# A change to a kernel

A Trainium2 kernel in raw Bass. Each change is traced through the code before it is run; then its result is given, and at the end why.

## The inputs

From the reference program:

~~~python
D_MODEL = 1024
BATCH = 1
SEQ = 512
DEPTH = 2
DEC_BATCH = 8
DEC_SEQ = 8
PAST_LEN = 4096
PAGE_SIZE = 128
N_A_LAYERS = (DEPTH + 1) // 2
N_C_LAYERS = DEPTH // 2
A_HEADS = 4
A_DK = 128
A_DV = 128
A_CONV = 4
A_CHUNK = 64
A_QK = A_HEADS * A_DK
A_V = A_HEADS * A_DV
A_CONV_CH = 2 * A_QK + A_V
B_GROUPS = 4
B_GW = 128
B_WINDOWS = (2, 4, 8, 16)
B_HIST = max(B_WINDOWS) - 1
B_WIDTH = B_GROUPS * B_GW
EVEN_IN = A_CONV_CH + A_V + 2 * A_HEADS + B_WIDTH
EVEN_MIX = A_V + B_WIDTH
C_WIDTH = D_MODEL
C_HEADS = 4
C_HW = C_WIDTH // C_HEADS
C_CONV = 4
C_GATE = 8.0
ODD_IN = 2 * C_WIDTH
N_EXPERTS = 16
N_GROUPS = 4
EPG = N_EXPERTS // N_GROUPS
TOP_GROUPS = 1
TOP_K = 2
D_EXPERT = 512
ALPHA = (2 * DEPTH) ** 0.25
BETA_INIT = (8 * DEPTH) ** -0.25
LN_EPS = 1e-5
RMS_EPS = 1e-6
F32 = jnp.float32
kernel_name = 'hybrid_deltanet_pool_rglru_moe_step'
~~~

The reference program's inputs, by name, type and shape:

~~~text
x_prompt: float32 [1, 512, 1024]
x_sample: float32 [8, 8, 1024]
state_delta: float32 [1, 8, 4, 128, 128]
state_delta_conv: float32 [1, 8, 3, 1536]
state_pool: float32 [1, 8, 15, 512]
state_lru: float32 [1, 8, 1024]
state_lru_conv: float32 [1, 8, 3, 1024]
ab_w_in: float32 [1, 1024, 2568]
a_conv_w: float32 [1, 4, 1536]
a_log_decay: float32 [1, 4]
a_dt_bias: float32 [1, 4]
a_norm_w: float32 [1, 128]
b_w_group: float32 [1, 4, 128, 128]
b_scale: float32 [1, 512]
ab_w_out: float32 [1, 1024, 1024]
c_w_in: float32 [1, 1024, 2048]
c_conv_w: float32 [1, 4, 1024]
c_conv_b: float32 [1, 1024]
c_w_r: float32 [1, 4, 256, 256]
c_b_r: float32 [1, 1024]
c_w_i: float32 [1, 4, 256, 256]
c_b_i: float32 [1, 1024]
c_lambda: float32 [1, 1024]
c_w_out: float32 [1, 1024, 1024]
ln_mix_g: float32 [2, 1024]
ln_mix_b: float32 [2, 1024]
ln_ffn_g: float32 [2, 1024]
ln_ffn_b: float32 [2, 1024]
router_w: float32 [1024, 16]
router_bias: float32 [16]
moe_w_gate: float32 [2, 16, 1024, 512]
moe_w_up: float32 [2, 16, 1024, 512]
moe_w_down: float32 [2, 16, 512, 1024]
~~~

## The kernel

This version passes the check below. Parts that the changes do not touch are left out, as marked.

~~~python
import concourse.bass as bass
from concourse import mybir
F32 = mybir.dt.float32
I32 = mybir.dt.int32
ALU = mybir.AluOpType
ACT = mybir.ActivationFunctionType
AX = mybir.AxisListType
P = 128
D = 1024
KD = D // P
TP, NS, LS = 512, 8, 8
TS = NS * LS
T = TP + TS
NT = 5
ROWS = [P] * (TP // P) + [TS]
NCHUNK = 12
NH = 4
# ... lines 18 to 28 left out
EXT_P, EXT_S = CONV - 1 + TP, CONV - 1 + LS
EXT = EXT_P + NS * EXT_S
UEP, UES = HIST + TP, HIST + LS
# ... lines 32 to 41 stand in the diff
        return instruction.then_inc(self.sem, 1)
    def wait(self, engine, n, name):
        engine.wait_ge(self.sem, self.at(n, name))
def hybrid_trunk(nc, x_prompt, x_sample, state_delta, state_delta_conv, state_pool, state_lru, state_lru_conv,
# ... lines 46 to 52 left out
    ctx = ExitStack()
    with ctx:
        def sb(name, shape, dt=F32):
# ... lines 56 to 63 stand in the diff
        X = sb("X", [P, NT, D])
        XT = sb("XT", [P, KD, T])
        LNP = sb("LNP", [P, 2, 2, D])
        work = sb("work", [P, WORK])
        ident = sb("ident", [P, P])
        ones = sb("ones", [P, P])
        m_strict_bd = sb("m_strict_bd", [P, P])
        m_strict_off = sb("m_strict_off", [P, P])
        m_strict_s = sb("m_strict_s", [TS, TS])
        m_incl = sb("m_incl", [P, P])
        m_incl_s = sb("m_incl_s", [TS, TS])
# ... lines 75 to 85 left out
        par = sb("par", [P, 88])
        COL = sb("COL", [P, NT, 68])
# ... lines 88 to 100 left out
        bank = [ctx.enter_context(nc.psum_tensor(f"bank{i}", [P, 512], F32)) for i in range(8)]
        def heads_of(b, n=P, m=P):
            return bank[b][:, :].rearrange("p (h c) -> p h c", h=4)[0:n, :, 0:m]
# ... lines 104 to 114 left out
        QKV = view(8192, (NCHUNK, T))
        Z = view(15104, (NH, T))
        U = view(17408, (NH, UE))
        gB = view(20252, (NH, T))
        INV = view(22556, (8, T))
        SS = view(22556, (NS * NH, P))
# ... lines 121 to 129 left out
        POOLED = view(32699, (NH, T))
        chistT = view(31277, (NCHUNK, 24))
# ... lines 132 to 139 stand in the diff
        tails = view(35003, (27, NCHUNK))
        utail = view(30125, (NH, NS * HIST))
# ... lines 142 to 145 left out
        XC = view(16896, (KD, T))
        R_ = view(21504, (KD, T))
        GI = view(26112, (KD, T))
# ... lines 149 to 156 left out
        lru_last = work[:, 33937:33937 + 72]
# ... lines 158 to 172 left out
        class Own:
            def __init__(self, engine, s):
                self.engine, self.s, self.n = engine, s, 0
# ... lines 176 to 185 left out
        ss_in, wg_in, wo_in, wri_in, hist1_in = sem("ss_in"), sem("wg_in"), sem("wo_in"), sem("wri_in"), sem("hist1_in")
# ... lines 187 to 193 left out
        sq_done, ssq_ps, inv_done, tail_done = sem("sq_done"), sem("ssq_ps"), sem("inv_done"), sem("tail_done")
# ... lines 195 to 197 left out
        gained = sem("gained")
        utail_done = sem("utail_done")
# ... lines 200 to 210 stand in the diff
                      [f"s{h}" for h in range(NH)])
        e_act = steps("sample_act", ["vb", "dbd", "dt", "eg", "pt0", "pt1", "nw", "ut"])
        e_pool = steps("sample_pool", ["max", "min", "bd", "incl", "qd"] + [f"ub{h}" for h in range(NH)])
        s_zeroed = sem("s_zeroed")
        rms_sq, rms_ps, rms_eps, rms_root, rms_inv = sem("rms_sq"), sem("rms_ps"), sem("rms_eps"), sem("rms_root"), sem("rms_inv")
        rmsb_ps, rmsb_out, mix_a, group_ps, mix_b = sem("rmsb_ps"), sem("rmsb_out"), sem("mix_a"), sem("group_ps"), sem("mix_b")
        out_ps = sem("out_ps")
# ... lines 218 to 233 left out
        ov = [{n: sem(f"ov{l}_{n}") for n in ("pe", "act", "dve", "w", "xg", "stored")} for l in range(2)]
# ... lines 235 to 240 left out
        lru_gate_ps, lru_gates_done = sem("lru_gate_ps"), sem("lru_gates_done")
        lru_hist_ps, lru_hist_out, lru_par = sem("lru_hist_ps"), sem("lru_hist_out"), sem("lru_par")
        proj1_ps, proj1_out, conv1_done, tail1_done = sem("proj1_ps"), sem("proj1_out"), sem("conv1_done"), sem("tail1_done")
        lru_a, lru_a2, lru_t, lru_w, lru_root, lru_x, lru_h, ext1_zeroed = (
            sem(f"lru_{n}") for n in ("a", "a2", "t", "w", "root", "x", "h", "ext_zeroed"))
        st1_ps, st1_out = sem("st1_ps"), sem("st1_out")
        def tile_cols(t):
            return slice(P * t, P * t + ROWS[t])
# ... lines 249 to 265 left out
        def _(sp):
# ... lines 267 to 303 left out
            def overflow(l):
                s = ov[l]
                sp.wait_ge(pos_ready, l + 1)
                most = sp.value_load(over_i[0:1, 0:1], min_val=0, max_val=T)
# ... lines 308 to 354 left out
            cols = [256 * i for i in range(6)] + [2056, 2312] + [1536, 1792]
# ... lines 356 to 399 left out
        def _(pe):
            mm, tr = nc.tensor.matmul, nc.tensor.transpose
# ... lines 402 to 427 left out
            def delta_prompt(b):
                cols = tile_cols(b)
# ... lines 430 to 502 left out
            def delta_samples():
                b, n = NT - 1, TS
                cols = tile_cols(b)
# ... lines 506 to 574 left out
            def mixer0():
# ... lines 576 to 592 left out
                for c in range(NPROJ):
# ... lines 594 to 603 left out
                    if 11 <= c < 15:
# ... lines 605 to 610 left out
                        mm(bank[5][:, 0:TS], sel_gc[:, h, :], RT[0:68, TP:T], start=True, stop=True).then_inc(gcb_ps, 1)
# ... lines 612 to 618 left out
                pe.wait_ge(tail_done, NCHUNK)
# ... lines 620 to 629 left out
                pe.wait_ge(silu_done, NCHUNK)
# ... lines 631 to 641 left out
                e_dve.wait(pe, 0, "s3")
                for g in range(NH):
# ... lines 644 to 646 left out
                    mm(bank[3][:, 0:TS], WG[:, g, :], POOLED[:, g, TP:T], start=True, stop=True).then_inc(group_ps, 1)
                pe.wait_ge(rms_inv, 1)
                for h in range(NH):
                    if h >= 2:
                        pe.wait_ge(rmsb_out, h - 1)
                    bb = (4, 0)[h % 2]
# ... lines 653 to 658 stand in the diff
                        pe.wait_ge(norm_sum, 2 * l * NT + t - 1)
                    for half in range(2):
                        for k in range(KD):
                            last = mm(bank[2 * (t % 2) + half][0:ROWS[t], :], XT[:, k, tile_cols(t)],
                                      WO0[:, k, 512 * half:512 * half + 512], start=(k == 0), stop=(k == KD - 1))
                    last.then_inc(out_ps, 1)
            def logits(l, tiles):
                n = 1 + 2 * l
                for t in tiles:
                    pe.wait_ge(xt_lo, n * NT + t + 1)
                    pe.wait_ge(xt_hi, n * NT + t + 1)
                    for k in range(KD):
                        last = mm(bank[2][0:ROWS[t], NE * t:NE * t + NE], XT[:, k, tile_cols(t)], rw[:, k, :],
                                  start=(k == 0), stop=(k == KD - 1))
# ... lines 673 to 683 stand in the diff
                pe.wait_ge(router_in, 32)
                pe.wait_ge(norm_sum, 2 * l * NT + most)
                logits(l, range(most))
                to_channels(n, (most,))
                logits(l, (most,)).then_inc(logits_ps, 1)
# ... lines 689 to 726 left out
            def experts(l):
                base = NE * l
                def step(i, v):
# ... lines 730 to 750 left out
            def overflow(l):
                s = ov[l]
                most = pe.value_load(over_i[0:1, 0:1], min_val=0, max_val=T)
# ... lines 754 to 782 left out
            def mixer1():
# ... lines 784 to 791 left out
                tr(bank[2][:, 0:64], par_rows1[0:64, :], ident[0:64, 0:64]).then_inc(lru_hist_ps, 1)
# ... lines 793 to 799 left out
                for m in range(KD):
                    for n in range(2):
# ... lines 802 to 804 left out
                        b0 = (4, 0, 2, 6)[j % 4]
                        for k in range(2):
                            w = WRI[:, n, 2 * (m // 2) + k, P * (m % 2):P * (m % 2) + P]
                            x = XC[:, 2 * (m // 2) + k, :]
                            mm(bank[b0][:, :], w, x[:, 0:TP], start=(k == 0), stop=(k == 1))
                            last = mm(bank[b0 + 1][:, 0:TS], w, x[:, TP:T], start=(k == 0), stop=(k == 1))
                        last.then_inc(lru_gate_ps, 1)
                pe.wait_ge(lru_gates_done, 16)
                pe.wait_ge(tail1_done, KD)
                for g in range(2):
# ... lines 815 to 822 stand in the diff
                out_and_route(l)
                experts(l)
# ... lines 825 to 828 left out
        def _(act):
            def copy(out, in_, scale=1.0):
                return nc.scalar.activation(out, in_, ACT.Copy, scale=scale)
            def to_channels(n, tiles=range(NT)):
                for t in tiles:
                    act.wait_ge(xt_ps, n * NT + t + 1)
                    copy(XT[:, 4:8, tile_cols(t)], heads_of(TILE_BANK(t) + 1, P, ROWS[t])).then_inc(xt_hi, 1)
            def gates():
                act.wait_ge(consts_ready, 1)
                act.wait_ge(ab_ps, 1)
                nc.scalar.activation(RT[0:4, 0:TP], bank[4][0:4, :], ACT.Sigmoid).then_inc(gate_act, 1)
                nc.scalar.activation(RT[0:4, TP:T], bank[5][0:4, 0:TS], ACT.Sigmoid).then_inc(gate_act, 1)
                act.wait_ge(gates_in, 32)
                nc.scalar.activation(gpar[32:36, 1:2], gpar[32:36, 1:2], ACT.Exp).then_inc(gate_act, 1)
                act.wait_ge(gate_dve, 1)
# ... lines 844 to 862 stand in the diff
                d_act.end(copy(nwT, heads_of(6), -1.0), b, "nw")
                d_pe.wait(act, b, "o")
                d_act.end(copy(QKV[:, 8:12, tile_cols(b)], heads_of(1)), b, "o")
            def delta_samples():
                b, n = NT - 1, TS
                e_pe.wait(act, 0, "vtr")
# ... lines 869 to 871 left out
                e_pool.wait(act, 0, "max")
                e_act.end(nc.scalar.activation(dmx[0:n, :, 0:n], dmx[0:n, :, 0:n], ACT.Exp, scale=-1.0), 0, "dbd")
                e_pool.wait(act, 0, "min")
                e_act.end(nc.scalar.activation(dmn[0:n, :, 0:n], dmn[0:n, :, 0:n], ACT.Exp), 0, "dt")
                e_act.end(nc.scalar.activation(egB[:, :, 0:n], gB[:, :, tile_cols(b)], ACT.Exp), 0, "eg")
                for r in range(2):
                    e_pe.wait(act, 0, "pt" if r == 0 else "pt1")
                    e_act.end(copy((PTa, PTb)[r][0:n, :, 0:n], heads_of(4 if r == 0 else 6, n, n)), 0, f"pt{r}")
                e_pe.wait(act, 0, "nw")
                e_act.end(copy(nwT[:, :, 0:n], heads_of(6, P, n), -1.0), 0, "nw")
                e_pe.wait(act, 0, "ut")
                e_act.end(copy(Yo[:, :, 0:n], heads_of(0)[:, :, 0:n]), 0, "ut")
            def mixer0():
                gates()
                for c in range(NPROJ):
                    pb, sbk = bank[c % 3], bank[(3, 6, 7)[c % 3]]
                    act.wait_ge(proj_ps, c + 1)
                    if c < NCHUNK:
                        if c >= 3:
                            act.wait_ge(conv_done, c - 2)
                            act.wait_ge(tail_done, c - 2)
# ... lines 893 to 896 left out
                    elif c < 16:
                        g = c - NCHUNK
                        copy(U[:, g, HIST:UEP], pb[:, :])
                        copy(U[:, g, UEP:UE].rearrange("p (s l) -> p s l", s=NS)[:, :, HIST:],
                             sbk[:, 0:TS].rearrange("p (s l) -> p s l", s=NS)).then_inc(proj_out, 1)
                    else:
                        nc.scalar.activation(Z[:, c - 16, 0:TP], pb[:, :], ACT.Silu)
                        nc.scalar.activation(Z[:, c - 16, TP:T], sbk[:, 0:TS], ACT.Silu).then_inc(proj_out, 1)
                    if 1 <= c <= NCHUNK:
                        n = c - 1
                        act.wait_ge(conv_done, n + 1)
                        nc.scalar.activation(QKV[:, n, :], CV[:, n % 2, :], ACT.Silu).then_inc(silu_done, 1)
                        if n < 8:
# ... lines 910 to 912 left out
                            nc.scalar.activation(SQ[:, n % 2, :], QKV[:, n, :], ACT.Square).then_inc(sq_done, 1)
                    if 11 <= c < 15:
# ... lines 915 to 917 left out
                        copy(gB[:, h, TP:T], bank[5][:, 0:TS]).then_inc(gcb_out, 1)
# ... lines 919 to 925 left out
                nc.scalar.activation(ecol[:, :, :], COL[:, :, 32:36], ACT.Exp).then_inc(egl_done, 1)
                nc.scalar.activation(kdc[:, :, :], COL[:, :, 64:68], ACT.Exp).then_inc(egl_done, 1)
                nc.scalar.activation(egl[:, :, 0:4], gB[:, :, 0:TP].rearrange("p h (c l) -> p h c l", l=P)[:, :, :, P - 1],
# ... lines 929 to 934 stand in the diff
                e_dve.wait(act, 0, "o")
                nc.scalar.activation(gB, QKV[:, 8:12, :], ACT.Square).then_inc(rms_sq, 1)
                for g in range(NH):
                    act.wait_ge(group_ps, g + 1)
                    sc = par[:, 48 + g:49 + g]
                    copy(XT[:, NH + g, 0:TP], bank[2][:, :], sc)
                    copy(XT[:, NH + g, TP:T], bank[3][:, 0:TS], sc).then_inc(mix_b, 1)
                act.wait_ge(rms_eps, 1)
                nc.scalar.activation(gB[0:NH, 0, :], gB[0:NH, 0, :], ACT.Sqrt).then_inc(rms_root, 1)
            def norm(q):
# ... lines 945 to 948 left out
                def root(t):
                    act.wait_ge(norm_stats, q * NT + t + 1)
                    r = ROWS[t]
                    nc.scalar.activation(lnw[0:r, t, 14:15], lnw[0:r, t, 13:14], ACT.Sqrt).then_inc(norm_root, 1)
                def scaled(t):
                    act.wait_ge(norm_coef, q * NT + t + 1)
                    r = ROWS[t]
                    nc.scalar.activation(X[0:r, t, :], X[0:r, t, :], ACT.Identity, bias=lnw[0:r, t, 15:16],
                                         scale=lnw[0:r, t, 14:15]).then_inc(norm_scaled, 1)
# ... lines 958 to 981 left out
            def experts(l):
# ... lines 983 to 990 left out
                def result(pairs, u, g, e):
                    act.wait_ge(y0_ps, g + 1)
                    at_least(act, y_stored[u], arrivals(l, pairs - 1))
                    copy(YO[u][:, 0:512], bank[7][:, :]).then_inc(y0_out, 1)
                    act.wait_ge(y0_out, g + 1)
                    act.wait_ge(y1_out, g + 1)
                    act.dma_start(y_view(l)[0, :, bass.ds(e, 1), :].rearrange("s o d -> s (o d)"), YO[u])\
                       .then_inc(y_stored[u], 16)
                def step(i, v):
# ... lines 1000 to 1015 left out
            def overflow(l):
                s = ov[l]
                act.wait_ge(pos_ready, l + 1)
                most = act.value_load(over_i[0:1, 0:1], min_val=0, max_val=T)
                with act.If(most > P):
                    for u in range(2):
                        act.wait_ge(y_stored[u], arrivals(l, 8))
                    with act.Fori(1, BLOCKS) as b:
                        with act.Fori(0, NE) as e:
# ... lines 1025 to 1028 left out
                            copy(HT, heads_of(7)).then_inc(s["act"], 1)
                            ov_wait(act, l, n, "y_ps")
                            copy(YO[0][:, 0:512], bank[7][:, :]).then_inc(s["act"], 1)
# ... lines 1032 to 1036 left out
            def mixer1():
                act.wait_ge(lru_par, 1)
                nc.scalar.activation(par[:, 80:88], par[:, 80:88], ACT.Exp).then_inc(lru_par, 1)
                act.wait_ge(lru_par, 2)
                nc.scalar.activation(par[:, 80:88], par[:, 80:88], ACT.Ln, bias=ones[:, 0:1]).then_inc(lru_par, 1)
                for c in range(16):
                    pb, sbk = bank[c % 3], bank[(3, 6, 7)[c % 3]]
                    act.wait_ge(proj1_ps, c + 1)
                    if c < KD:
                        nc.scalar.activation(YB[:, c, 0:TP], pb[:, :], ACT.Gelu_apprx_tanh)
                        nc.scalar.activation(YB[:, c, TP:T], sbk[:, 0:TS], ACT.Gelu_apprx_tanh).then_inc(proj1_out, 1)
                    else:
                        m = c - KD
                        if m >= 3:
                            act.wait_ge(conv1_done, m - 2)
                            act.wait_ge(tail1_done, m - 2)
                        buf = EXT1[m % 3]
# ... lines 1054 to 1079 stand in the diff
                norm(2 * l)
                route(l)
                experts(l)
# ... lines 1083 to 1087 left out
        def _(dve):
            mine = Own(dve, own["dve"])
            V = nc.vector
            def to_channels(n, tiles=range(NT)):
                for t in tiles:
                    dve.wait_ge(xt_ps, n * NT + t + 1)
                    V.tensor_copy(XT[:, 0:4, tile_cols(t)], heads_of(TILE_BANK(t), P, ROWS[t])).then_inc(xt_lo, 1)
# ... lines 1095 to 1118 left out
            def conv(c, buf, hist, out, taps, bias):
                mine(V.tensor_copy(ext_samples(buf)[:, :, 0:CONV - 1], hist.rearrange("p (s j) -> p s j", s=NS)))
                mine.settle()
                for j in range(CONV):
# ... lines 1123 to 1131 left out
                        if j < CONV - 1:
                            mine(last)
# ... lines 1134 to 1144 stand in the diff
                        last = V.tensor_scalar(to[:, h, :], heads_of(0)[:, h, :], by[:, b, h:h + 1], None, ALU.mult)
                    d_dve.end(last, b, name)
                d_pe.wait(dve, b, "gram")
                for name, to, mask, ready in (("p0", Pa, Dbd, "bd"), ("off", Noff, Doff, "off")):
                    d_pool.wait(dve, b, ready)
                    for h in range(NH):
                        last = V.scalar_tensor_tensor(to[:, h, :], heads_of(2)[:, h, :], COL[:, b, h:h + 1],
                                                      mask[:, h, :], ALU.mult, ALU.mult)
                    d_dve.end(last, b, name)
                d_pe.wait(dve, b, "qk")
                d_pool.wait(dve, b, "incl")
                d_dve.end(V.tensor_tensor(aT, heads_of(3), DTm, ALU.mult), b, "a")
                d_act.wait(dve, b, "pt0")
                d_dve.end(V.tensor_tensor(TT, PTa, ident[:, :].unsqueeze(1).broadcast_to([P, NH, P]), ALU.add), b, "tt0")
                for r in range(1, 6):
                    d_pe.wait(dve, b, f"p{r}")
                    d_dve.end(V.tensor_copy((Pa, Pb)[r % 2], heads_of(5)), b, f"p{r}")
# ... lines 1162 to 1167 stand in the diff
                d_dve.wait(dve, b, "tt5")
                d_dve.end(V.tensor_tensor(TT, TT, heads_of(7), ALU.add), b, "tt6")
                d_pe.wait(dve, b, "un")
                d_dve.end(V.tensor_copy(un, heads_of(0)), b, "un")
                d_pe.wait(dve, b, "sn")
                if b:
                    d_dve.wait(dve, b - 1, "s")
                for h in range(NH):
                    last = V.scalar_tensor_tensor(SP_[:, h, :], SP_[:, h, :], egl[:, h, b:b + 1], heads_of(2)[:, h, :],
                                                  ALU.mult, ALU.add)
                d_dve.end(last, b, "s")
            def delta_samples():
                b, n = NT - 1, TS
                cols = tile_cols(b)
# ... lines 1182 to 1185 left out
                e_pe.wait(dve, 0, "ktr")
# ... lines 1187 to 1191 left out
                e_pe.wait(dve, 0, "gram")
                e_pool.wait(dve, 0, "bd")
# ... lines 1194 to 1197 left out
                e_pe.wait(dve, 0, "qk")
                e_pool.wait(dve, 0, "incl")
                e_dve.end(V.tensor_tensor(aT[0:n, :, 0:n], heads_of(3, n, n), DTm[0:n, :, 0:n], ALU.mult), 0, "a")
                e_act.wait(dve, 0, "pt0")
                tt = TT[0:n, :, 0:n]
                e_dve.end(V.tensor_tensor(tt, PTa[0:n, :, 0:n], ident[0:n, 0:n].unsqueeze(1).broadcast_to([n, NH, n]),
                                          ALU.add), 0, "tt0")
                for r in (1, 2):
                    e_pe.wait(dve, 0, f"p{r}")
# ... lines 1207 to 1211 left out
                e_dve.end(V.tensor_copy(un[0:n, :, :], heads_of(4, n)), 0, "un")
# ... lines 1213 to 1216 left out
                for h in range(NH):
                    e_pe.wait(dve, 0, f"sn{h}")
                    for s in range(NS):
                        st = SS[:, NH * s + h, :]
# ... lines 1221 to 1223 left out
            def mixer0():
# ... lines 1225 to 1235 left out
                V.tensor_copy(par[:, 0:53], bank[2][:, 0:53]).then_inc(hist_out, 1)
                gates()
                dve.wait_ge(hist_out, 3)
                for c in range(NCHUNK):
# ... lines 1240 to 1242 left out
                    conv(c, EXTB[c % 3], chistT[:, c, :], CV[:, c % 2, :], NCHUNK, None).then_inc(conv_done, 1)
# ... lines 1244 to 1251 left out
                dve.wait_ge(silu_done, NCHUNK)
# ... lines 1253 to 1257 left out
                V.tensor_copy(COL[0:TS, 4, :], bank[4][0:TS, 272:340]).then_inc(col_out, 1)
                for g, w in enumerate(WINDOWS):
# ... lines 1260 to 1267 left out
                    V.tensor_tensor(POOLED[:, g, 0:w], POOLED[:, g, 0:w], u[:, HIST:HIST + w], ALU.subtract)\
# ... lines 1269 to 1271 left out
                V.tensor_copy(rows_out[0:120, 512:1024], bank[5][0:120, :])
                V.tensor_copy(rows_out[0:108, 1024:1408], bank[6][0:108, 0:384]).then_inc(strow_out, 1)
# ... lines 1274 to 1279 stand in the diff
                delta_samples()
                dve.wait_ge(rms_ps, 1)
                V.tensor_scalar(gB[0:NH, 0, 0:TP], bank[6][0:NH, :], RMS_EPS, None, ALU.add)
                V.tensor_scalar(gB[0:NH, 0, TP:T], bank[7][0:NH, 0:TS], RMS_EPS, None, ALU.add).then_inc(rms_eps, 1)
                dve.wait_ge(rms_root, 1)
                V.reciprocal(gB[0:NH, 0, :], gB[0:NH, 0, :]).then_inc(rms_inv, 1)
                for h in range(NH):
                    dve.wait_ge(rmsb_ps, h + 1)
                    bb, o = (4, 0)[h % 2], QKV[:, 8 + h, :]
                    V.scalar_tensor_tensor(XT[:, h, 0:TP], o[:, 0:TP], par[:, 52:53], bank[bb][:, :], ALU.mult, ALU.mult)
                    V.scalar_tensor_tensor(XT[:, h, TP:T], o[:, TP:T], par[:, 52:53], bank[bb + 1][:, 0:TS], ALU.mult,
                                           ALU.mult).then_inc(rmsb_out, 1)
            def norm(q):
                l = q // 2
                def stats(t):
                    r, n = ROWS[t], q * NT + t
                    x, w = X[0:r, t, :], lnw[0:r, t, :]
                    if q % 2 == 0:
                        dve.wait_ge(out_ps, l * NT + t + 1)
# ... lines 1299 to 1323 left out
                def finish(t):
                    r = ROWS[t]
                    gain, bias = LNP[0:r, q % 2, 0, :], LNP[0:r, q % 2, 1, :]
# ... lines 1327 to 1425 left out
            def experts(l):
# ... lines 1427 to 1436 left out
                def result(pairs, u, g):
                    dve.wait_ge(y1_ps, g + 1)
                    at_least(dve, y_stored[u], arrivals(l, pairs - 1))
                    V.tensor_copy(YO[u][:, 512:1024], bank[6][:, :]).then_inc(y1_out, 1)
                def step(i, v):
# ... lines 1442 to 1457 left out
            def overflow(l):
                s = ov[l]
                dve.wait_ge(pos_ready, l + 1)
                most = dve.value_load(over_i[0:1, 0:1], min_val=0, max_val=T)
# ... lines 1462 to 1473 left out
            def mixer1():
# ... lines 1475 to 1479 left out
                V.tensor_copy(par[:, 0:64], bank[2][:, 0:64]).then_inc(lru_hist_out, 1)
# ... lines 1481 to 1491 left out
                for m in range(KD):
                    dve.wait_ge(proj1_out, KD + m + 1)
# ... lines 1494 to 1505 stand in the diff
                    mine(V.tensor_tensor(bt, R_[:, m, :], bt, ALU.mult))
                    mine(V.tensor_tensor(lru_init[:, m, :], samples(a)[:, :, 0], lstateT[:, m, :], ALU.mult))
# ... lines 1508 to 1511 left out
                    mine(V.tensor_tensor_scan(h, a, bt, 0.0, ALU.mult, ALU.add))
                    mine.settle()
# ... lines 1514 to 1519 stand in the diff
                dve.wait_ge(st1_ps, 2)
                V.tensor_copy(rows_out[0:72, 256:384], bank[5][0:72, 0:128]).then_inc(st1_out, 1)
# ... lines 1522 to 1532 left out
        def _(pool):
            mine = Own(pool, own["pool"])
            G = nc.gpsimd
# ... lines 1536 to 1541 left out
            def constants():
# ... lines 1543 to 1580 left out
                G.tensor_copy(inv_cnt[:, :], iota_i[:, :]).then_inc(consts_ready, 1)
            def tail(ready, n, buf, to, c, done):
                pool.wait_ge(ready, n)
                G.tensor_copy(to[:, 0:3, c], buf[:, TP:TP + 3])
                G.tensor_copy(to[:, 3:27, c].rearrange("p (s j) -> p s j", s=NS), ext_samples(buf)[:, :, LS:LS + 3])\
# ... lines 1586 to 1593 stand in the diff
                st.end(G.tensor_scalar(cut(dmn), cut(dif), 0.0, None, ALU.min), i, "min")
                ac.wait(pool, i, "dbd")
                st.end(G.tensor_tensor(cut(Dbd), cut(dmx), spread(strict, n), ALU.mult), i, "bd")
                if off is not None:
# ... lines 1598 to 1603 stand in the diff
                st.end(G.tensor_tensor(to, QKV[:, 0:4, cols], egB[:, :, 0:n], ALU.mult), i, "qd")
            def mixer0():
                for n, src in enumerate((a_dt_bias, a_log_decay)):
                    pool.dma_start(gpar[32:36, n:n + 1], src.rearrange("o h -> h o")).then_inc(gates_in, 16)
                for c in range(NCHUNK):
                    tail(proj_out, c + 1, EXTB[c % 3], tails, c, tail_done)
                pool.wait_ge(conv_done, NCHUNK)
                for g in range(NH):
                    pool.wait_ge(proj_out, NCHUNK + g + 1)
# ... lines 1613 to 1628 left out
                for h in range(NH):
                    G.tensor_tensor(QKV[:, 4 + h, :], QKV[:, 4 + h, :], INV[:, 4 + h, :], ALU.mult).then_inc(k_scaled, 1)
# ... lines 1631 to 1639 stand in the diff
                        e_pe.wait(pool, 0, f"sn{h - 1}")
                    e_pool.end(G.tensor_tensor(UB[0:TS, :, :], un[0:TS, h, :].unsqueeze(1).broadcast_to([TS, NS, P]),
                                               own_sample[:, :].unsqueeze(2).broadcast_to([TS, NS, P]), ALU.mult),
                               0, f"ub{h}")
                for h in range(NH):
                    pool.wait_ge(rmsb_out, h + 1)
                    G.tensor_tensor(XT[:, h, :], XT[:, h, :], Z[:, h, :], ALU.mult).then_inc(mix_a, 1)
            def select_and_bias(l):
# ... lines 1648 to 1662 left out
                for t in range(NT - 1):
                    pool.wait_ge(gained, l * (NT - 1) + t + 1)
                    G.tensor_tensor(X[:, t, :], X[:, t, :], LNP[:, 1, 1, :], ALU.add).then_inc(norm_done, 1)
# ... lines 1666 to 1705 left out
            def mixer1():
                for buf in EXT1:
                    last = G.memset(buf[:, 0:CONV - 1], 0.0)
# ... lines 1709 to 1725 stand in the diff
                experts(l)
                select_and_bias(l)
# ... lines 1728 to 1752 left out
~~~

## The check

Each version is built for the chip and then run in the instruction-level simulator with its race detector on. The run must end, and the outputs must be finite and agree with the reference within bounds. A version can fail by a data race, a semaphore race, a deadlock, NaN or inf, wrong values, a read of memory that it has not written, or a refusal by the build. The simulator fills memory that was never written with NaN and refuses most reads of bytes that still belong to an earlier tile.

## Change 1, to the kernel above

~~~diff
--- before.py
+++ after.py
@@ -32,10 +32,14 @@
 UE = UEP + NS * UES
 WORK = 35340
 class Steps:
-    def __init__(self, sem, names):
-        self.sem, self.names, self.made = sem, names, 0
+    def __init__(self, sem, names, rounds=1, ahead=()):
+        self.sem, self.made = sem, 0
+        order = [(0, name) for name in names if name in ahead]
+        for n in range(rounds):
+            order += [(n + 1 if name in ahead else n, name) for name in names if name not in ahead or n + 1 < rounds]
+        self.count = {step: i + 1 for i, step in enumerate(order)}
     def at(self, n, name):
-        return n * len(self.names) + self.names.index(name) + 1
+        return self.count[n, name]
     def end(self, instruction, n, name):
         self.made += 1
         assert self.made == self.at(n, name), (self.made, n, name)
@@ -56,8 +60,8 @@
             return ctx.enter_context(nc.sbuf_tensor(name, shape, dt))
         def sem(name):
             return ctx.enter_context(nc.semaphore(name))
-        def steps(name, names):
-            return Steps(sem(name), names)
+        def steps(name, names, rounds=1, ahead=()):
+            return Steps(sem(name), names, rounds, ahead)
         x_rows = [nc.dram_tensor(f"x_rows{l}", [T, D], F32).ap() for l in range(2)]
         slot_list = [nc.dram_tensor(f"slot_list{l}", [SLOTS, 1], I32).ap() for l in range(2)]
         y_rows = [nc.dram_tensor(f"y_rows{l}", [SLOTS, D], F32).ap() for l in range(2)]
@@ -132,8 +136,9 @@
         RT, RA, RB, keep = (work[:, 15104 + T * i:15104 + T * i + T] for i in range(4))
         slot = [view(512 * s, (NH, P)) for s in range(16)] + \
                [view(27164 + 512 * s, (NH, P)) for s in range(8)]
-        (kbg, kd, vb, dif, dmx, dmn, Dbd, Doff, DTm, aT, Pa, Pb, PTa, PTb, TT, Noff,
-         TB, Yo, nwT, un, egB, SP_, UB0, UB1) = slot
+        kbg, kd, vb, Pa, Pb, PTa, PTb, aT, TT, Noff, TB, Yo, nwT, un = slot[0:14]
+        dif, dmx, Dbd, egB, _, SP_ = slot[16:22]
+        dmn, DTm, Doff = dif, dif, dmx
         UB = view(27164 + 512 * 6, (NS, P))
         WO0 = view(0, (KD, D))
         WG = view(31277, (NH, P))
@@ -200,11 +205,14 @@
         strow_ps, strow_out = sem("strow_ps"), sem("strow_out")
         d_pe = steps("delta_pe", ["ktr", "vtr", "gram", "qk", "pt"] +
                      [f"{a}{r}" for r in range(1, 6) for a in ("p", "pt", "x")][:-2] + ["x5"] +
-                     ["tb", "y", "x6", "nw", "un", "o", "sn"])
-        d_dve = steps("delta_dve", ["dif", "kbg", "kd", "p0", "off", "a", "tt0"] +
-                      [f"{a}{r}" for r in range(1, 6) for a in ("p", "tt")] + ["y", "tt6", "un", "s"])
-        d_act = steps("delta_act", ["vb", "dbd", "dt", "eg", "pt0", "pt1", "pt2", "pt3", "pt4", "tb", "nw", "o"])
-        d_pool = steps("delta_pool", ["max", "min", "bd", "off", "incl", "qd"])
+                     ["tb", "y", "x6", "nw", "un", "o", "sn"], NT - 1)
+        d_dve = steps("delta_dve", ["kbg", "kd", "p0", "off", "a", "tt0", "p1", "tt1", "dif"] +
+                      [f"{a}{r}" for r in range(2, 6) for a in ("p", "tt")] + ["y", "tt6", "un", "s"],
+                      NT - 1, ("dif",))
+        d_act = steps("delta_act", ["vb", "pt0", "pt1", "dbd", "dt", "pt2", "eg", "pt3", "pt4", "tb", "nw", "o"],
+                      NT - 1, ("dbd", "dt", "eg"))
+        d_pool = steps("delta_pool", ["qd", "max", "min", "bd", "off", "incl"], NT - 1,
+                       ("max", "min", "bd", "off", "incl"))
         e_pe = steps("sample_pe", ["ktr", "vtr", "gram", "qk", "pt", "p1", "pt1", "x1", "p2", "x2", "nw", "ut", "un",
                                    "o"] + [f"sn{h}" for h in range(NH)])
         e_dve = steps("sample_dve", ["dif", "kbg", "kd", "p0", "a", "tt0", "p1", "tt1", "p2", "tt2", "un", "o"] +
@@ -653,6 +661,14 @@
                     mm(bank[bb][:, :], sel_row[:, h, :], gB[0:NH, 0, 0:TP], start=True, stop=True)
                     mm(bank[bb + 1][:, 0:TS], sel_row[:, h, :], gB[0:NH, 0, TP:T], start=True, stop=True)\
                         .then_inc(rmsb_ps, 1)
+            def out_part(t, ks, ends):
+                for half in range(2):
+                    for k in ks:
+                        last = mm(bank[2 * (t % 2) + half][0:ROWS[t], :], XT[:, k, tile_cols(t)],
+                                  WO0[:, k, 512 * half:512 * half + 512], start=(k == ks[0] and not ends),
+                                  stop=(k == ks[-1] and ends))
+                if ends:
+                    last.then_inc(out_ps, 1)
             def out_projection(l, tiles):
                 for t in tiles:
                     if t >= 2:
@@ -673,11 +689,22 @@
                 return last
             def out_and_route(l):
                 n, most = 1 + 2 * l, NT - 1
-                pe.wait_ge(mix_a, NH + KD * l)
+                pe.wait_ge(wo_in, 16 * (l + 1))
                 if l == 0:
                     pe.wait_ge(mix_b, NH)
-                pe.wait_ge(wo_in, 16 * (l + 1))
-                out_projection(l, range(most))
+                    early, late = range(NH, KD), range(NH)
+                else:
+                    pe.wait_ge(mix_a, NH + NH)
+                    early, late = range(NH), range(NH, KD)
+                for t in range(2):
+                    out_part(t, early, False)
+                if l == 1:
+                    pe.wait_ge(lru_h, KD)
+                    tr(bank[5][0:72, 0:P], lru_last, ident[:, :]).then_inc(st1_ps, 1)
+                pe.wait_ge(mix_a, NH + KD * l)
+                for t in range(2):
+                    out_part(t, late, True)
+                out_projection(l, range(2, most))
                 to_channels(n, (0, 1))
                 out_projection(l, (most,))
                 to_channels(n, (2, 3))
@@ -815,8 +842,6 @@
                     last = tr(bank[4][0:108, P * g:P * g + P], tails1[:, :, :]
                               .rearrange("p j c -> p (j c)")[:, 108 * g:108 * g + 108], ident[:, :])
                 last.then_inc(st1_ps, 1)
-                pe.wait_ge(lru_h, KD)
-                tr(bank[5][0:72, 0:P], lru_last, ident[:, :]).then_inc(st1_ps, 1)
             to_channels(0)
             mixer0()
             for l in range(2):
@@ -844,19 +869,25 @@
                 nc.scalar.activation(RB[32:36, :], RB[32:36, :], ACT.Exp).then_inc(gate_act, 1)
                 act.wait_ge(gate_act, 4)
                 nc.scalar.activation(RB[32:36, :], RB[32:36, :], ACT.Ln, bias=ones[32:36, 0:1]).then_inc(gate_act, 1)
-            def delta_prompt(b):
-                d_pe.wait(act, b, "vtr")
-                for h in range(NH):
-                    last = copy(vb[:, h, :], heads_of(1)[:, h, :], COL[:, b, h:h + 1])
-                d_act.end(last, b, "vb")
+            def decays(b):
                 d_pool.wait(act, b, "max")
                 d_act.end(nc.scalar.activation(dmx, dmx, ACT.Exp, scale=-1.0), b, "dbd")
                 d_pool.wait(act, b, "min")
                 d_act.end(nc.scalar.activation(dmn, dmn, ACT.Exp), b, "dt")
+            def chunk_decay(b):
                 d_act.end(nc.scalar.activation(egB, gB[:, :, tile_cols(b)], ACT.Exp), b, "eg")
+            def delta_prompt(b):
+                d_pe.wait(act, b, "vtr")
+                for h in range(NH):
+                    last = copy(vb[:, h, :], heads_of(1)[:, h, :], COL[:, b, h:h + 1])
+                d_act.end(last, b, "vb")
                 for r in range(5):
                     d_pe.wait(act, b, "pt" if r == 0 else f"pt{r}")
                     d_act.end(copy((PTa, PTb)[r % 2], heads_of(4 if r == 0 else 6)), b, f"pt{r}")
+                    if r == 1 and b + 1 < NT - 1:
+                        decays(b + 1)
+                    if r == 2 and b + 1 < NT - 1:
+                        chunk_decay(b + 1)
                 d_pe.wait(act, b, "tb")
                 d_act.end(copy(TB, heads_of(4)), b, "tb")
                 d_pe.wait(act, b, "nw")
@@ -929,6 +960,8 @@
                                      ACT.Exp).then_inc(egl_done, 1)
                 nc.scalar.activation(egl[:, :, 4:12], gB[:, :, TP:T].rearrange("p h (c l) -> p h c l", l=LS)[:, :, :, LS - 1],
                                      ACT.Exp).then_inc(egl_done, 1)
+                decays(0)
+                chunk_decay(0)
                 for b in range(NT - 1):
                     delta_prompt(b)
                 delta_samples()
@@ -1054,26 +1087,27 @@
                         copy(buf[:, CONV - 1:EXT_P], pb[:, :])
                         copy(ext_samples(buf)[:, :, CONV - 1:], sbk[:, 0:TS].rearrange("p (s l) -> p s l", s=NS))\
                             .then_inc(proj1_out, 1)
-                for m in range(KD):
-                    for n, (to, b_at) in enumerate(((R_, 40), (GI, 48))):
-                        j = 2 * m + n
-                        act.wait_ge(lru_gate_ps, j + 1)
-                        b0 = (4, 0, 2, 6)[j % 4]
-                        bias = par[:, b_at + m:b_at + m + 1]
-                        nc.scalar.activation(to[:, m, 0:TP], bank[b0][:, :], ACT.Sigmoid, bias=bias)
-                        nc.scalar.activation(to[:, m, TP:T], bank[b0 + 1][:, 0:TS], ACT.Sigmoid, bias=bias)\
-                            .then_inc(lru_gates_done, 1)
-                act.wait_ge(lru_gates_done, 16)
                 act.wait_ge(lru_par, 4)
-                for m in range(KD):
-                    nc.scalar.activation(XT[:, m, :], R_[:, m, :], ACT.Exp, scale=par[:, 72 + m:73 + m])\
-                        .then_inc(lru_a, 1)
-                    act.wait_ge(lru_a, m + 1)
-                    nc.scalar.activation(R_[:, m, :], R_[:, m, :], ACT.Tanh, scale=par[:, 64 + m:65 + m])\
-                        .then_inc(lru_t, 1)
-                for m in range(KD):
-                    act.wait_ge(lru_w, m + 1)
-                    nc.scalar.activation(R_[:, m, :], R_[:, m, :], ACT.Sqrt).then_inc(lru_root, 1)
+                for ms in (range(KD // 2), range(KD // 2, KD)):
+                    for m in ms:
+                        for n, (to, b_at) in enumerate(((R_, 40), (GI, 48))):
+                            j = 2 * m + n
+                            act.wait_ge(lru_gate_ps, j + 1)
+                            b0 = (4, 0, 2, 6)[j % 4]
+                            bias = par[:, b_at + m:b_at + m + 1]
+                            nc.scalar.activation(to[:, m, 0:TP], bank[b0][:, :], ACT.Sigmoid, bias=bias)
+                            nc.scalar.activation(to[:, m, TP:T], bank[b0 + 1][:, 0:TS], ACT.Sigmoid, bias=bias)\
+                                .then_inc(lru_gates_done, 1)
+                    act.wait_ge(lru_gates_done, 2 * ms[-1] + 2)
+                    for m in ms:
+                        nc.scalar.activation(XT[:, m, :], R_[:, m, :], ACT.Exp, scale=par[:, 72 + m:73 + m])\
+                            .then_inc(lru_a, 1)
+                        act.wait_ge(lru_a, m + 1)
+                        nc.scalar.activation(R_[:, m, :], R_[:, m, :], ACT.Tanh, scale=par[:, 64 + m:65 + m])\
+                            .then_inc(lru_t, 1)
+                    for m in ms:
+                        act.wait_ge(lru_w, m + 1)
+                        nc.scalar.activation(R_[:, m, :], R_[:, m, :], ACT.Sqrt).then_inc(lru_root, 1)
             to_channels(0)
             mixer0()
             for l in range(2):
@@ -1134,11 +1168,12 @@
                     if j < CONV - 1:
                         mine.settle()
                 return last
+            def differences(b):
+                for h in range(NH):
+                    last = V.tensor_scalar(dif[:, h, :], gB[:, h, tile_cols(b)], COL[:, b, 32 + h:33 + h], None,
+                                           ALU.subtract)
+                d_dve.end(last, b, "dif")
             def delta_prompt(b):
-                cols = tile_cols(b)
-                for h in range(NH):
-                    last = V.tensor_scalar(dif[:, h, :], gB[:, h, cols], COL[:, b, 32 + h:33 + h], None, ALU.subtract)
-                d_dve.end(last, b, "dif")
                 d_pe.wait(dve, b, "ktr")
                 for name, to, by in (("kbg", kbg, kbgc), ("kd", kd, kdc)):
                     for h in range(NH):
@@ -1162,6 +1197,8 @@
                     d_pe.wait(dve, b, f"x{r}")
                     d_dve.wait(dve, b, f"tt{r - 1}")
                     d_dve.end(V.tensor_tensor(TT, TT, heads_of(7), ALU.add), b, f"tt{r}")
+                    if r == 1 and b + 1 < NT - 1:
+                        differences(b + 1)
                 d_pe.wait(dve, b, "y")
                 d_dve.end(V.tensor_copy(Yo, heads_of(5)), b, "y")
                 d_pe.wait(dve, b, "x6")
@@ -1274,6 +1311,8 @@
                 dve.wait_ge(egl_done, 4)
                 mine(V.tensor_tensor(kbgc[:, :, :], COL[:, :, 0:4], ecol[:, :, :], ALU.mult))
                 mine.settle()
+                dve.wait_ge(tail_done, NCHUNK)
+                differences(0)
                 dve.wait_ge(proj_ps, NPROJ)
                 for b in range(NT - 1):
                     delta_prompt(b)
@@ -1494,12 +1533,12 @@
                     if m < 3:
                         dve.wait_ge(ext1_zeroed, 1)
                     conv(m, EXT1[m % 3], lhistT[:, m, :], XC[:, m, :], KD, par[:, 32 + m:33 + m]).then_inc(conv1_done, 1)
-                for m in range(KD):
+                def root_input(m):
                     dve.wait_ge(lru_t, m + 1)
                     dve.wait_ge(lru_a2, m + 1)
                     V.scalar_tensor_tensor(R_[:, m, :], TMP[:, m % 2, :], 1.0, R_[:, m, :], ALU.add, ALU.mult)\
                         .then_inc(lru_w, 1)
-                for m in range(KD):
+                def recurrence(m):
                     a, bt, h = XT[:, m, :], GI[:, m, :], XC[:, m, :]
                     dve.wait_ge(lru_root, m + 1)
                     dve.wait_ge(lru_x, m + 1)
@@ -1514,6 +1553,11 @@
                     V.tensor_copy(lru_last[:, m:m + 1], h[:, TP - 1:TP])
                     V.tensor_copy(lru_last[:, 8:72].rearrange("p (s c) -> p s c", s=NS)[:, :, m],
                                   samples(h)[:, :, LS - 1]).then_inc(lru_h, 1)
+                for ms in (range(KD // 2), range(KD // 2, KD)):
+                    for m in ms:
+                        root_input(m)
+                    for m in ms:
+                        recurrence(m)
                 dve.wait_ge(norm_done, 2 * NT)
                 dve.wait_ge(st1_ps, 1)
                 V.tensor_copy(rows_out[0:108, 0:256], bank[4][0:108, 0:256]).then_inc(st1_out, 1)
@@ -1586,8 +1630,7 @@
                     .then_inc(done, 1)
             def spread(mask, n):
                 return mask[0:n, 0:n].unsqueeze(1).broadcast_to([n, NH, n])
-            def delta(st, b, n, dv, ac, pe_, i, strict, incl, off):
-                cols = tile_cols(b)
+            def decays(st, n, dv, ac, i, strict, incl, off):
                 cut = lambda x: x[0:n, :, 0:n]
                 dv.wait(pool, i, "dif")
                 st.end(G.tensor_scalar(cut(dmx), cut(dif), 0.0, None, ALU.max), i, "max")
@@ -1598,6 +1641,8 @@
                     st.end(G.tensor_tensor(cut(Doff), cut(dmx), spread(off, n), ALU.mult), i, "off")
                 ac.wait(pool, i, "dt")
                 st.end(G.tensor_tensor(cut(DTm), cut(dmn), spread(incl, n), ALU.mult), i, "incl")
+            def decayed_q(st, b, n, ac, pe_, i, off):
+                cols = tile_cols(b)
                 ac.wait(pool, i, "eg")
                 pe_.wait(pool, i, "qk")
                 to = QKV[:, 0:4, cols] if off is not None else nwT[:, :, n:2 * n]
@@ -1631,9 +1676,13 @@
                 pool.wait_ge(silu_done, NCHUNK)
                 pool.wait_ge(strow_out, 1)
                 G.memset(SP_, 0.0).then_inc(s_zeroed, 1)
+                decays(d_pool, P, d_dve, d_act, 0, m_strict_bd, m_incl, m_strict_off)
                 for b in range(NT - 1):
-                    delta(d_pool, b, P, d_dve, d_act, d_pe, b, m_strict_bd, m_incl, m_strict_off)
-                delta(e_pool, NT - 1, TS, e_dve, e_act, e_pe, 0, m_strict_s, m_incl_s, None)
+                    decayed_q(d_pool, b, P, d_act, d_pe, b, m_strict_off)
+                    if b + 1 < NT - 1:
+                        decays(d_pool, P, d_dve, d_act, b + 1, m_strict_bd, m_incl, m_strict_off)
+                decays(e_pool, TS, e_dve, e_act, 0, m_strict_s, m_incl_s, None)
+                decayed_q(e_pool, NT - 1, TS, e_act, e_pe, 0, None)
                 e_dve.wait(pool, 0, "un")
                 for h in range(NH):
                     if h:
@@ -1709,17 +1758,30 @@
                 last.then_inc(ext1_zeroed, 1)
                 for m in range(KD):
                     tail(proj1_out, KD + m + 1, EXT1[m % 3], tails1, m, tail1_done)
-                pool.wait_ge(lru_gates_done, 16)
                 pool.wait_ge(conv1_done, KD)
-                for m in range(KD):
+                def gated_input(m):
+                    pool.wait_ge(lru_gates_done, 2 * m + 2)
+                    G.tensor_tensor(GI[:, m, :], GI[:, m, :], XC[:, m, :], ALU.mult).then_inc(lru_x, 1)
+                def squared(m):
                     pool.wait_ge(lru_a, m + 1)
                     if m >= 2:
                         pool.wait_ge(lru_w, m - 1)
                     G.tensor_tensor(TMP[:, m % 2, :], XT[:, m, :], XT[:, m, :], ALU.mult).then_inc(lru_a2, 1)
-                    G.tensor_tensor(GI[:, m, :], GI[:, m, :], XC[:, m, :], ALU.mult).then_inc(lru_x, 1)
-                for m in range(KD):
+                def result(m):
                     pool.wait_ge(lru_h, m + 1)
                     G.tensor_tensor(XT[:, m, :], XC[:, m, :], YB[:, m, :], ALU.mult).then_inc(mix_a, 1)
+                half = KD // 2
+                for m in range(half):
+                    gated_input(m)
+                for m in range(half):
+                    squared(m)
+                for m in range(half):
+                    gated_input(half + m)
+                    result(m)
+                for m in range(half):
+                    squared(half + m)
+                for m in range(half):
+                    result(half + m)
             constants()
             mixer0()
             for l in range(2):
~~~

### Trace

1. Hunks in order.
 - `Steps`: counts become a table with `rounds` and `ahead`.
 - Slots: `Pa`…`un` move to slots 3-13; `dif,dmx,Dbd,egB` go to 16-19; `dmn,DTm` alias `dif`, and `Doff` aliases `dmx`.
 - The `d_dve`, `d_act` and `d_pool` name lists are reordered.
 - PE: `out_part` is added. `out_and_route` splits the k range for tiles 0 and 1 (banks 0-3) and moves the `mix_a` wait. The `lru_last` transpose (bank 5) moves into it.
 - ACT: `decays`/`chunk_decay` are hoisted a chunk ahead; the LRU gates, exp, tanh and sqrt run in halves.
 - DVE: `differences` hoisted, `tail_done` wait added, LRU in halves.
 - Pool: `delta` is split in two, LRU in halves.

2. Do the new counts match the issue order?
 - `d_dve`: dif0 is 1, then kbg0, kd0, p0, off, a, tt0, p1, tt1, dif1, p2… The code calls `differences(b + 1)` after tt1 at `r == 1`. Match.
 - `d_act`: dbd0, dt0, eg0, vb0, pt0, pt1, dbd1, dt1, pt2, eg1, pt3… The code runs `decays(b + 1)` after pt1 and `chunk_decay` after pt2. Match.
 - `d_pool`: max, min, bd, off, incl of 0, then qd0, max1… Match.
 - In round 3 the ahead names are dropped, as the `b + 1 < NT - 1` guards do. The e_ lists have one round and no ahead names. The assertion in `end` holds.

3. Aliases within one chunk. `max` reads dif into dmx, and `min` rewrites dif in place. ACT exponentiates each after its own count. `bd` reads dmx before `off` overwrites it in place, both on Pool; `incl` waits `dt` and overwrites dif. Each in-place output has exactly its input's pattern. Consistent.

4. Aliases across chunks, b=0 to 1.
 - dif1 overwrites DTm(0). Its reader is DVE `"a"`, which waited `incl` 0, and DVE waits for its own tt0, issued after `"a"`, before tt1 and dif1.
 - max1 overwrites Doff(0). DVE `off` 0 precedes dif1, which Pool waits for. Dbd is covered the same way through p0.
 - egB(1) is written after ACT waited `min` 1, and on Pool qd0 (the egB reader) is issued ahead of max1 and min1, with min1's count covering it.
 - Chunk 3 to the samples: DVE writes the sample dif after its own wait for tt5, issued after a(3), and the sample eg follows `e_pool` min, itself after qd3. Closed by these waits.

5. Does the hoisting make a cycle? ACT at decays(1) needs max1, which needs dif1, tt1 and x1. In the PE order, x1 stands before p2 and pt2, so it needs ACT only up to pt0, already issued. Pool reaches max1 after qd0, which needs eg0 (issued) and PE qk0. No cycle. For chunk 0, dif0 needs `egl_done` 4, which ACT issues before `decays(0)`.

6. First writes into 27164 and up. `differences(0)` now stands before DVE's wait for `proj_ps` NPROJ. The projection guard concerns slots 0-15, which dif has left. `dve.wait_ge(tail_done, NCHUNK)` suggests that the conv buffers lie there; that wait covers Pool's reads, and DVE's earlier `dve.wait_ge(silu_done, NCHUNK)`, behind ACT's `conv_done` waits, covers its own conv reads. The views at lines 121-129 are left out, so any other tenant cannot be checked. ACT and Pool reach dmx and egB only after dif0.

7. `un`, `nwT`, `Yo`, `TB` now lie under `WO0 = view(0, (KD, D))`, spanning 0-8192. Could the WO load arrive too early? SP's wait is left out. `kd` was already in slot 1 and is needed at least as long as the state updates. Pool's `ub3`, the last reader of `un`, goes before the sn3 that consumes UB. Nothing printed goes wrong.

8. Layer 0 of `out_and_route`. Old first waits: `pe.wait_ge(mix_a, NH + KD * l)`, `mix_b`, `wo_in`. New: `wo_in` 16, `mix_b` 4, then `out_part(0, range(4, 8), False)` writing banks 0 and 1, and `out_part(1, ...)` writing banks 2 and 3. Who last used these banks?
 - Banks 2 and 3 held the group products. ACT reads them in `copy(XT[:, NH + g, 0:TP], bank[2][:, :], sc)` and the bank 3 copy, ending with `mix_b`. Waiting for 4 closes them.
 - Banks 0 and 1: PE's rmsb loop uses `bb = (4, 0)[h % 2]`, so h=0 takes 4/5, h=1 takes 0/1, h=2 takes 4/5, h=3 takes 0/1. The loop waits only `rmsb_out` h-1, thus 2 at h=3. That covers the read of h=1, not that of h=3.
 - For h=3, DVE waits `rmsb_ps` 4 and reads `bank[bb]` and `bank[bb + 1]`, banks 0 and 1, then increments `rmsb_out` to 4.

9. Is that read ordered before the early matmul? Formerly `mix_a` 4 did it: Pool waits `rmsb_out` h+1 before each `mix_a`, so 4 implied DVE had finished. Now that wait stands after both early parts. `mix_b` comes from ACT after `group_ps` and implies nothing about DVE's h=3 step. `wo_in` counts the weight DMA; its visible purpose concerns slots 0-15, and no printed line ties it to `rmsb_out`. PE's own queue orders its writes, not DVE's reads. So after the h=3 matmul PE may write bank 0 with start=True while DVE still reads it. The Trainium skill's PSUM page states that the hardware does not arbitrate a TensorE write against a VectorE read of one bank and quadrant: it raises a collision and the data may be wrong. This is an unordered pair in the printed code.

10. Layer 1, same function. Banks 0-3 were last read by ACT gates, and PE waited `lru_gates_done` 16 before the tail transposes; bank 5 is covered too. `mix_a` 8 covers XT 0-3 and `mix_a` 12 the late part. `lru_h` 8 covers the transpose. Nothing else touches the open groups of banks 0-3.

11. LRU halves.
 - ACT's Exp into XT[0..3] waits gates 8, so the gate matmuls through m=3, issued after the projection, are done.
 - DVE's recurrence overwrites XC 0-3, while PE's later gates read only XC 4-7.
 - Pool squared(4) waits `lru_w` 3, freeing TMP slot 0.
 - Pool `gated_input(4)` before `result(0)` needs gates 10, which ACT issues once its first square roots finish; those need DVE `root_input` 0-3 and Pool `squared` 0-3, already issued. No cycle.

12. Weighing: counts, aliases and halves hold on the printed lines. The fault met first is in layer 0, the early projection into banks 0 and 1 against DVE's h=3 rms read, left unordered by moving the `mix_a` wait. Stale or overwritten values would be its consequence, but the detector should report the unordered pair first. The only doubt is a hidden SP wait before the WO load. Forecast: a data race on PSUM.

Verdict before the run: it fails with a data race (chance of passing: 8 in 100).

### Result

The version failed with a data race.

~~~text
PsumBankConflict: PSUM bank conflict (core 0): DVE READ(bank0) and the earlier PE WRITE(bank0) both use PSUM bank 0, partitions 0-31, and nothing orders them: the earlier instruction is PE instruction #1005 and engine DVE is only synchronized with PE instructions through #1001.
Prior Instruction I-1586 :  PE Matmult out=[dt.float32@bank0_set:[[512, 128], [1, 512]]] in=[dt.float32@work_set+7168:[[35340, 128], [1, 512]], dt.float32@XT_set+4032:[[4608, 128], [1, 128]]] start_tensor_calc=False stop_tensor_calc=False tile_size=(128, 128) tile_position=(0, 0) 
Current Instruction I-4827 : DVE TensorScalarPtr wait:S[rmsb_ps]>=4 out=[dt.float32@XT_set+1728:[[4608, 128], [1, 512]]] in=[dt.float32@work_set+14528:[[35340, 128], [1, 512]], dt.float32@par_set+52:[[88, 128], [1, 1]], dt.float32@bank0_set:[[512, 128], [1, 512]]] op0=AluOpType.mult reverse0=False op1=AluOpType.mult reverse1=False apply_transpose=False is_tensor_scalar_addr=False is_scalar_tensor_tensor=True is_tensor_tensor_scan=False negate_second_output=False 
~~~

## Trying a fix

Steps 8 and 9 found it: Matmult #1005 is the early part's k=7 on tile 0, writing bank0, and the DVE read behind `rmsb_ps` >= 4 is head 3's. PE must wait for `rmsb_out` 4; this keeps the early start, unlike restoring the `mix_a` wait.

~~~diff
--- before.py
+++ after.py
@@ -693,4 +693,5 @@
                 if l == 0:
                     pe.wait_ge(mix_b, NH)
+                    pe.wait_ge(rmsb_out, NH)
                     early, late = range(NH, KD), range(NH)
                 else:
~~~

The fourth `rmsb_out` comes on DVE's last read of banks 0 and 1, so both reads of head 3 precede the early matmuls. PE has already issued all four `rmsb_ps`, so the wait closes no cycle. Layer 1 has its own gate waits. The remaining risk is a later fault that the stop hid, in the halved recurrence or the open accumulation groups; steps 10 and 11 found none there. Chance of passing: 87 in 100.

The patched version passed the check.

The run confirms that the added wait puts the early matmuls behind DVE's head 3 reads, and no second fault showed; the patched version was not run on a chip. The patch cures the fault. It gives up the overlap of layer 0's early part with those reads and keeps the one with Pool's `mix_a` multiplications. The passing run tested the other hunks together, so none is proven alone.

## Why change 1 failed

The rule, in the message, is that uses of one PSUM bank on the same partitions by two engines need an order. Before the change the chain `rmsb_ps`, `rmsb_out`, `mix_a` gave it through DVE and Pool. On a chip (not run) there is harm: PE may replace the product before DVE reads it, and the Trainium skill's PSUM page says that overlap raises `PSUM_COLLISION`, unarbitrated.

The trace in hindsight. Steps 8 and 9 decided it, and they hold.

Step 12's doubt, "a hidden SP wait before the WO load", is settled: no ordering through `wo_in` reached the detector. Steps 6 and 7 rested partly on left-out lines: the views at lines 121-129 and SP's wait. The patched version keeps the aliases, reordered counts and LRU halves of steps 2 to 5, 10 and 11 and passes, so the check raised no fault there; that says nothing of the chip.

To carry over. When part of a matmul group is moved ahead of a wait, list for each PSUM bank it writes the last use, read or write, on every other engine, and check that the remaining waits imply that use's final loop trip, not just an earlier one.
